# A change to a kernel

A Trainium2 kernel in raw Bass. Each change is traced through the code before it is run; then its result is given, and at the end why.

## The inputs

From the reference program:

~~~python
D_MODEL = 1024
BATCH = 1
SEQ = 256
DEPTH = 4
DEC_BATCH = 8
DEC_SEQ = 1
PAST_LEN = 256
PAGE_SIZE = 128
N_MIXERS = 3
N_LAYERS_A = (DEPTH + 2) // 3
N_LAYERS_B = (DEPTH + 1) // 3
N_LAYERS_C = DEPTH // 3
EPS = 1e-6
A_CHUNK = 128
A_HALF = 3 * D_MODEL
A_GROUPS = 8
A_GROUP_DIM = A_HALF // A_GROUPS
GLA_HEADS = 4
GLA_DK = D_MODEL // 2 // GLA_HEADS
GLA_DV = D_MODEL // GLA_HEADS
GLA_GATE_RANK = 16
GLA_GATE_NORM = 16.0
GLA_CHUNK = 64
GLA_PROJ = 2 * GLA_HEADS * GLA_DK + 2 * GLA_HEADS * GLA_DV + GLA_GATE_RANK
MOBA_HEADS = 16
MOBA_DH = D_MODEL // MOBA_HEADS
MOBA_BLOCK = 256
MOBA_TOPK = 3
MOBA_QBLK = 8
REL_BUCKETS = 32
REL_MAX_DIST = 128
D_FF = -(-8 * D_MODEL // (3 * 256)) * 256
kernel_name = "interleaved_sgu_gla_moba_decoder_step"
~~~

The reference program's inputs, by name, type and shape:

~~~text
x_prompt: float32 [1, 256, 1024]
x_sample: float32 [8, 1, 1024]
cache_k: float32 [1, 20, 128, 16, 64]
cache_v: float32 [1, 20, 128, 16, 64]
page_table: int32 [8, 2]
state_gla: float32 [1, 8, 4, 128, 256]
norm_mix: float32 [4, 1024]
norm_ffn: float32 [4, 1024]
norm_final: float32 [1024]
w_in_a: float32 [2, 1024, 6144]
ln_a_g: float32 [2, 3072]
ln_a_b: float32 [2, 3072]
w_s_a: float32 [2, 8, 128, 128]
b_s_a: float32 [2, 8, 128]
w_out_a: float32 [2, 3072, 1024]
w_in_b: float32 [1, 1024, 3088]
w_gate_b: float32 [1, 16, 512]
b_gate_b: float32 [1, 512]
gn_b: float32 [1, 256]
w_out_b: float32 [1, 1024, 1024]
w_in_c: float32 [1, 1024, 3072]
w_out_c: float32 [1, 1024, 1024]
rel_bias: float32 [32, 16]
w_up: float32 [4, 1024, 5632]
w_down: float32 [4, 2816, 1024]
~~~

## The kernel

This version passes the check below. Parts that the changes do not touch are left out, as marked.

~~~python
from contextlib import ExitStack
import concourse.bass as bass
from concourse import mybir
import numpy as np
F32 = mybir.dt.float32
F32R = mybir.dt.float32r
I32 = mybir.dt.int32
ALU = mybir.AluOpType
ACT = mybir.ActivationFunctionType
AX = mybir.AxisListType
P = 128
D = 1024
# ... lines 13 to 28 left out
MH, DH = 16, 64
NPAGES = 2
NPOOL = NSAMP * NPAGES * 5 // 4
# ... lines 32 to 41 left out
PAGE_SLOTS = 4
NORM_STEPS = 4
SQ_STEPS = 2 * DC + 1
def need(eng, sem, value):
    if not isinstance(value, int) or value > 0:
        eng.wait_ge(sem, value)
def run_loop(eng, start, end, body, peel=False):
    if peel:
        body(start, True)
        start += 1
    if end - start == 1:
        body(start, False)
    elif start < end:
        with eng.Fori(start, end) as i:
            body(i, False)
def cut(i, size):
    return slice(i * size, (i + 1) * size) if isinstance(i, int) else bass.ds(i * size, size)
def one(i):
    return slice(i, i + 1) if isinstance(i, int) else bass.ds(i, 1)
# ... lines 61 to 71 left out
    def wait(self, eng, name):
        eng.wait_ge(self.sem, self.number[name])
# ... lines 74 to 95 left out
def build(nc, A):
    ph = make_plan()
    with ExitStack() as ctx:
# ... lines 99 to 105 left out
        def sb(name, shape, dt=F32):
            size = int(np.prod(shape[1:])) * 4
# ... lines 108 to 132 left out
        head_of = sb("head_of", [P, MH])
# ... lines 134 to 136 left out
        table = sb("table", [1, NSAMP * NPAGES], I32)
# ... lines 138 to 153 left out
        TAIL = DC * TOK * 4
# ... lines 155 to 194 left out
        strip = over("strip", "acth", TAIL, [P, MH, 2 * P])
        pages = over("pages", "actl", TAIL, [P, PAGE_SLOTS, D])
        q_row = over("q_row", "acth", 0, [P, 2, D])
        prod = over("prod", "actl", 0, [P, 2, D])
        relb = over("relb", "gs", 0, [BUCKETS, NSAMP, MH])
        of_strip = over("of_strip", "gs", 512, [BUCKETS, STRIP + 1])
        rows = over("rows", "gs", 2048, [MH, STRIP + 1])
        of_past = over("of_past", "sqsum", 0, [BUCKETS, SEQ + 1])
        sc = over("sc", "sq", 0, [P, NPAGES, P])
# ... lines 204 to 212 left out
        sp_tok = over("sp_tok", "xh", 5408, [P, NPAGES, NSAMP, 2 * MH])
        scratch = nc.dram_tensor("bias_by_distance", [MH, STRIP + 1], F32)
# ... lines 215 to 225 left out
        sq_done = sem("sq_done")
        ss_done = sem("ss_done")
# ... lines 228 to 266 left out
        keys_landed = [sem(f"keys_landed{s}") for s in range(PAGE_SLOTS)]
        values_landed = [sem(f"values_landed{s}") for s in range(PAGE_SLOTS)]
        bias_landed = sem("bias_landed")
        q_landed = [sem(f"q_landed{b}") for b in range(2)]
# ... lines 271 to 299 left out
        def stream(sp, name):
            pieces, step, n = pieces_of(name)
            base, per = ph[name]["piece"], len(pieces)
            def body(i, shift, between=None):
                for t, (w, c, k, col) in enumerate(pieces):
                    need(sp, w_lo, 2 * per * i + 2 * (base + t - SLOTS + 1))
                    at = i * step + (col + shift)
                    columns = slice(at, at + PW) if isinstance(at, int) else bass.ds(at, PW)
                    sp.dma_start(raw[:, t % SLOTS, 0:k, :], w[:, c:c + k, columns])\
                        .then_inc(raw_landed[t % SLOTS], 16)
                    if between is not None:
                        sp_keys(sp, between + per * i + t)
            if name[0] == "out" and name[1] % 3:
                body(0, 0, ph[name]["piece"] - ph[("in", 2)]["piece"] if name[1] == 2 else None)
                (sp_states if name[1] == 1 else sp_pages)(sp)
                body(1, 0)
            elif name == ("in", 2):
                for i in range(n):
                    body(i, 0, 0)
            elif name[0] == "in" and name[1] % 3 == 0:
                run_loop(sp, 0, n // 2, lambda i, f: body(i, HALF), peel=base == 0)
                run_loop(sp, n // 2, n, lambda i, f: body(i, -HALF))
            else:
                run_loop(sp, 0, n, lambda i, f: body(i, 0))
        def split_hi(act, landed, used, slot, half, k):
            act.wait_ge(raw_landed[slot], landed)
            need(act, mm_done, used)
            side = slice(half * P, half * P + P)
            act.activation(whi[:, slot, 0:k, side], raw[:, slot, 0:k, side], ACT.Copy)\
                .then_inc(w_hi, 1)
        def split_lo(dve, number, slot, half, k):
            dve.wait_ge(w_hi, number)
            side = slice(half * P, half * P + P)
            dve.tensor_tensor(wlo[:, slot, 0:k, side], raw[:, slot, 0:k, side],
                              whi[:, slot, 0:k, side].bitcast(F32), ALU.subtract)\
                .then_inc(w_lo, 1)
        def split_next(eng, name, i, t, half, last=False):
# ... lines 337 to 343 left out
            if eng is nc.vector:
# ... lines 345 to 348 left out
        def tile_mms(pe, bank, slot, half, chunks, rh, rl, c0, depth):
            side = slice(half * P, half * P + P)
            for c in chunks:
                pe.matmul(bank[:, 0:TOK], whi[:, slot, c, side], rh[:, c0 + c, :],
                          start=(c0 + c == 0), stop=False)
                pe.matmul(bank[:, 0:TOK], whi[:, slot, c, side], rl[:, c0 + c, :],
                          start=False, stop=False)
                mm = pe.matmul(bank[:, 0:TOK], wlo[:, slot, c, side], rh[:, c0 + c, :],
                               start=False, stop=(c0 + c == depth - 1))
            return mm
        def sum_squares(pe, norm):
# ... lines 360 to 367 left out
            need(pe, rms_done, norm)
            pe.matmul(SS[:, 0:TOK], ones[:, 0:P], sqsum[:, :], start=True, stop=True)\
                .then_inc(ss_done, 1)
        def turn_tile(pe, turn, func, j):
            pe.wait_ge(func_done, func + 1)
            need(pe, unturned, 2 * (turn - 1))
# ... lines 374 to 378 left out
        def pe_project(pe, name, start, end, turns_from=None, new_norm=None):
# ... lines 380 to 386 left out
            def body(i, first):
                for t in range(2):
                    for half in range(2):
                        pe.wait_ge(w_lo, 4 * i + (2 * (p0 + t) + half + 1))
                        j = 2 * t + half
                        need(pe, bank_read, t0 + 4 * i + j - BANKS + 1)
                        if first and new_norm is not None and j == 0:
                            for c in range(DC):
                                pe.wait_ge(xl_done, DC * new_norm + c + 1)
                                mm = tile_mms(pe, ps[j], t, half, [c], xh, xl, 0, DC)
                        else:
                            mm = tile_mms(pe, ps[j], t, half, range(KC), xh, xl, 0, DC)
                        mm.then_inc(mm_done, 1)
                        if first and new_norm is not None and j == 0:
                            sum_squares(pe, new_norm)
                        if turns_from is not None and not (first and j == 0):
                            turn(i, j - 1)
            run_loop(pe, start, end, body, peel=turns_from is not None or new_norm is not None)
            if turns_from is not None:
                turn(end - 1, BANKS - 1)
        def pe_out(pe, name):
# ... lines 408 to 412 left out
            def body(i, first):
                for t, (_, c0, k, _) in enumerate(pieces):
                    panel = t // (per // 2)
                    for half in range(2):
                        pe.wait_ge(w_lo, 2 * per * i + (2 * (at["piece"] + t) + half + 1))
                        j = 2 * panel + half
                        if c0 == 0:
                            need(pe, bank_read, at["tile"] + 4 * i + j - BANKS + 1)
                        if first and panel == 0 and half == 0:
                            for c in range(k):
                                pe.wait_ge(al_done, acts["act"] + c0 + c + 1)
                                mm = tile_mms(pe, ps[j], t % SLOTS, half, [c], acth, actl, c0, depth)
                        else:
                            mm = tile_mms(pe, ps[j], t % SLOTS, half, range(k), acth, actl, c0, depth)
                        mm.then_inc(mm_done, 1)
            run_loop(pe, 0, steps, body, peel=True)
# ... lines 429 to 433 left out
        def new_chunk_vector(dve, norm, gain, m, j, tile, tile_wait, add):
# ... lines 435 to 440 left out
            if norm is None:
                return
            need(dve, xl_done, DC * norm + m - 1)
            dve.wait_ge(bank_read, tile + 1)
            dve.tensor_scalar(xg[:, j % 2, :], chunk(x, m),
                              cols[:, one(m + gain)], None, ALU.mult).then_inc(gained, 1)
# ... lines 447 to 461 left out
        def vector_out(dve, name):
# ... lines 463 to 465 left out
            def body(i, last):
                for t in range(per):
                    for half in range(2):
                        whole = t % (per // 2) == per // 2 - 1
                        j = 2 * (t // (per // 2)) + half
                        if whole:
                            new_chunk_vector(dve, norm, gain_of(name), 4 * i + j, j,
                                             at["tile"] + 4 * i + j,
                                             (mm_done, mm_value(name, i, j)), True)
                        if half == 0:
                            split_next(dve, name, i, t, half, last)
                        if whole and norm is not None:
                            new_chunk_lo(dve, norm, 4 * i + j, j)
                        if half == 1:
                            split_next(dve, name, i, t, half, last)
            if norm is None:
                body(0, False)
                body(1, True)
            else:
                run_loop(dve, 0, 2, lambda i, f: body(i, False))
        def scalar_out(act, name):
            at = ph[name]
            per = len(pieces_of(name)[0])
            def body(i, last):
                for t in range(per):
                    for half in range(2):
                        if half == 0:
                            split_next(act, name, i, t, half, last)
                        if has_norm(name) and t % (per // 2) == per // 2 - 1:
                            j = 2 * (t // (per // 2)) + half
                            new_chunk_scalar(act, at["norm"], 4 * i + j, j)
                        if half == 1:
                            split_next(act, name, i, t, half, last)
            if not has_norm(name):
                body(0, False)
                body(1, True)
            else:
                run_loop(act, 0, 2, lambda i, f: body(i, False))
        def pool_squares(pool, name):
# ... lines 505 to 507 left out
            need(pool, ss_done, norm)
            pool.memset(sqsum[:, :], 0.0).then_inc(sq_done, 1)
            for_tiles = at["tile"]
            def body(m, first):
                pool.wait_ge(bank_read, m + (for_tiles + 1))
                pool.tensor_tensor(sq[:, :], chunk(x, m), chunk(x, m), ALU.mult)\
                    .then_inc(sq_done, 1)
                pool.wait_ge(sq_done, 2 * m + (base + 2))
                pool.tensor_tensor(sqsum[:, :], sqsum[:, :], sq[:, :], ALU.add).then_inc(sq_done, 1)
                pool.wait_ge(sq_done, 2 * m + (base + 3))
            run_loop(pool, 0, DC, body)
        def scalar_rms(act, norm):
            act.wait_ge(ss_done, norm + 1)
            need(act, rinv_done, norm)
# ... lines 522 to 527 left out
        def vector_up(dve, layer):
# ... lines 529 to 536 left out
            def body(i, first):
                if first:
                    vector_rinv(dve, at["norm"] - 1)
                for j in range(2):
                    need(dve, func_done, f0 + 2 * i + j - 1)
                    dve.wait_ge(mm_done, mm_value(name, i, j))
                    dve.tensor_tensor(tbuf[:, j, :], ps[j][:, 0:TOK], rinv[:, :], ALU.mult)\
                        .then_inc(bank_read, 1)
                    split_next(dve, name, i, 0, j)
                for j in range(2):
                    dve.wait_ge(func_done, f0 + 2 * i + j + 1)
                    dve.tensor_tensor(gs[:, j, :], gbuf[:, j, :], rinv[:, :], ALU.mult)\
                        .then_inc(gs_done, 1)
                for j in range(2):
                    dve.wait_ge(gs_done, g0 + 2 * i + j + 1)
                    dve.wait_ge(mm_done, mm_value(name, i, 2 + j))
                    need(dve, al_done, a0 + 2 * i + j - 1)
                    dve.tensor_tensor(abuf[:, j, :], ps[2 + j][:, 0:TOK], gs[:, j, :], ALU.mult)\
                        .then_inc(bank_read, 1)
                    if j == 1:
                        act_lo(i, 0)
                    split_next(dve, name, i, 1, j)
                act_lo(i, 1)
            run_loop(dve, 0, FC // 2, body, peel=True)
        def scalar_up(act, layer):
# ... lines 562 to 564 left out
            def body(i, first):
                if first:
                    scalar_rms(act, at["norm"] - 1)
                for j in range(2):
                    split_next(act, name, i, 0, j)
                    act.wait_ge(bank_read, t0 + 4 * i + j + 1)
                    if not first:
                        act.wait_ge(gs_done, g0 + 2 * i + j - 1)
                    act.activation(gbuf[:, j, :], tbuf[:, j, :], ACT.Silu).then_inc(func_done, 1)
                for j in range(2):
                    split_next(act, name, i, 1, j)
                    act.wait_ge(bank_read, t0 + 4 * i + 2 + j + 1)
                    act.activation(chunk(acth, 2 * i + j), abuf[:, j, :], ACT.Copy)\
                        .then_inc(ah_done, 1)
            run_loop(act, 0, FC // 2, body, peel=True)
# ... lines 580 to 594 left out
            act.dma_start(own[:, :], A["c_own"]).then_inc(const_landed, 16)
            act.dma_start(head_of[:, :], A["c_head_of"]).then_inc(const_landed, 16)
            act.dma_start(table[:, :], A["page_table"].rearrange("(o b) n -> o (b n)", o=1))\
                .then_inc(table_landed, 16)
        def pe_load(pe):
            pe.wait_ge(const_landed, 64)
            pe.wait_ge(cols_landed, 64)
            pe.transpose(TURN[0][:, 0:70], col_rows[:, :], ident[0:70, 0:70]).then_inc(cols_turned, 1)
            pe.wait_ge(in_landed, 32)
            for m in range(DC):
                need(pe, bank_read, m - BANKS + 1)
                bank = ps[m % BANKS]
                for b in range(NBLK):
                    pe.transpose(bank[:, b * P:(b + 1) * P], xin[:, b, m * P:(m + 1) * P], ident[:, :])
                pe.transpose(bank[:, SEQ:TOK], xin[0:NSAMP, NBLK, m * P:(m + 1) * P],
                             ident[0:NSAMP, 0:NSAMP]).then_inc(tile_made, 1)
        def vector_load(dve):
            dve.memset(eps[:, :], EPS).then_inc(ones_done, 1)
            dve.memset(ones[:, :], 1.0).then_inc(ones_done, 1)
            for half in range(2):
                split_lo(dve, half + 1, 0, half, KC)
            dve.wait_ge(cols_turned, 1)
            dve.tensor_copy(cols[:, :], TURN[0][:, 0:70]).then_inc(cols_done, 1)
            dve.wait_ge(cols_done, 1)
            for m in range(DC):
                new_chunk_vector(dve, 0, 0, m, m, m, (tile_made, m + 1), False)
                if m:
                    new_chunk_lo(dve, 0, m - 1, m - 1)
            new_chunk_lo(dve, 0, DC - 1, DC - 1)
            for half in range(2):
                split_lo(dve, half + 3, 1, half, KC)
        def scalar_load(act):
            for half in range(2):
                split_hi(act, 16, 0, 0, half, KC)
            for m in range(DC):
                new_chunk_scalar(act, 0, m, m)
                act.activation(x_sq[:, m, :], x[:, m, :], ACT.Square).then_inc(x_sq_done, 1)
            for half in range(2):
                split_hi(act, 16, 0, 1, half, KC)
        def vector_in(dve, name, start, end, whole=False, stats_of=None, norm_v=False,
                      sum_keys=False, first_of_phase=False):
            at = ph[name]
            def body(i, first):
                for t in range(2):
                    if first and first_of_phase and t == 0:
                        vector_rinv(dve, at["norm"] - 1)
                    for j in (2 * t, 2 * t + 1):
                        dve.wait_ge(mm_done, mm_value(name, i, j))
                        out = chunk(feat, 4 * i + j) if whole else tbuf[:, j, :]
                        if not whole:
                            need(dve, func_done, at["func"] + 4 * i + j - BANKS + 1)
                        dve.tensor_tensor(out, ps[j][:, 0:TOK], rinv[:, :], ALU.mult)\
                            .then_inc(bank_read, 1)
                        split_next(dve, name, i, t, j % 2)
# ... lines 649 to 660 stand in the diff
            dve.wait_ge(unturned, 8 * i + (2 * ph[name]["turn"] + 8))
            for b in range(NBLK + 1):
                src = vt[:, b, cut(i, 4 * P)] if b < NBLK else vts[:, cut(i, 4 * P)]
                n = P if b < NBLK else NSAMP
                dve.bn_stats(stats[0:n, b, one(i), :].rearrange("p a s -> p (a s)"), src)\
                    .then_inc(stats_done, 1)
        def scalar_in(act, name, start, end, func, turns=False, into_feat=None, reads_feat=False,
                      norm_v=False, first_of_phase=False):
            at = ph[name]
            partial = name[1] % 3 == 1
            def finish_turn(i, j):
                step = i + (-start)
                q = 4 * step + (at["turn"] + j)
                act.wait_ge(turned, q + 1)
                m = 4 * step + j
                if partial:
                    prompts, samples = v_tok, vs_tok
                else:
                    prompts, samples = vt, vts
                bank = TURN[j % 2]
                act.activation(prompts[:, :, cut(m, P)],
                               bank[:, 0:SEQ].rearrange("p (b t) -> p b t", b=NBLK), ACT.Copy)\
                    .then_inc(unturned, 1)
                act.activation(samples[:, cut(m, P)], bank[0:NSAMP, SEQ:SEQ + P], ACT.Copy)\
                    .then_inc(unturned, 1)
            def body(i, first):
                for t in range(2):
                    if first and first_of_phase and t == 0:
                        scalar_rms(act, at["norm"] - 1)
                    for j in (2 * t, 2 * t + 1):
                        split_next(act, name, i, t, j % 2)
                        if func is None:
                            continue
                        act.wait_ge(bank_read, at["tile"] + 4 * i + j + 1)
                        src = chunk(feat, 4 * i + j) if reads_feat else tbuf[:, j, :]
                        if turns:
                            need(act, turned, 4 * (i + (-start)) + (at["turn"] + j - BANKS + 1))
                            out = gbuf[:, j, :]
                        else:
                            out = chunk(feat, 4 * i + (j + into_feat))
                        act.activation(out, src, func).then_inc(func_done, 1)
                        if turns and not (first and j == 0):
                            finish_turn(i, j - 1)
                    if norm_v and t == 0:
                        scalar_norm_v(act, i + (-start))
            if turns and name[1]:
                act.wait_ge(stored, 16 * (0, 1, 2, 6)[name[1]])
            run_loop(act, start, end, body, peel=turns or first_of_phase)
            if turns:
                finish_turn(end - 1, BANKS - 1)
        def sgu_number(layer):
            return layer // 3
        def pool_sgu(pool, layer):
            s = sgu_number(layer)
            at = ph[("in", layer)]
            need(pool, tile_made, 1) if layer == 0 else pool.wait_ge(mm_done, 2 * at["piece"])
# ... lines 717 to 741 left out
            pool.tensor_scalar(v, v, moments[0:NSAMP, NBLK, 0:1], lninv[0:NSAMP, NBLK:NBLK + 1],
                               ALU.subtract, ALU.mult).then_inc(samples_normed, 1)
            pool.wait_ge(samples_normed, n + 1)
            pool.tensor_tensor(v, v, ln_gain[0:NSAMP, :], ALU.mult).then_inc(samples_normed, 1)
# ... lines 746 to 749 left out
        def vector_moments(dve, layer):
# ... lines 751 to 760 left out
            for b in range(NBLK + 1):
                n = P if b < NBLK else NSAMP
                dve.wait_ge(lninv_done, (NBLK + 1) * s + b + 1)
                dve.scalar_tensor_tensor(out=lnshift[0:n, b:b + 1], in0=moments[0:n, b, 0:1],
                                         scalar=-1.0, in1=lninv[0:n, b:b + 1], op0=ALU.mult,
                                         op1=ALU.mult).then_inc(lnshift_done, 1)
            dve.wait_ge(ln_landed, 32 * (s + 1))
            dve.wait_ge(w00_landed, 16 * (s + 1))
            dve.tensor_tensor(ws_diag[:, :, :],
                              ident[0:NSAMP, 0:NSAMP].unsqueeze(1).broadcast_to([NSAMP, GROUPS, NSAMP]),
                              w00[:, :].unsqueeze(2).broadcast_to([NSAMP, GROUPS, NSAMP]), ALU.mult)\
# ... lines 772 to 777 left out
        def vector_norm_v(dve, s, step):
# ... lines 779 to 781 left out
            for n, (row, op) in enumerate(((ln_gain, ALU.mult), (ln_bias, ALU.add))):
# ... lines 783 to 795 left out
        def pe_sgu(pe, layer):
# ... lines 797 to 806 left out
            for c in range(HC):
                g = c // GC
                bank = ps[c % BANKS]
                side = slice(c * P, (c + 1) * P)
                need(pe, bank_read, at["tile"] + c - BANKS + 1)
# ... lines 812 to 818 left out
        def vector_sgu(dve, layer):
# ... lines 820 to 827 left out
            for c in range(HC):
# ... lines 829 to 837 left out
                dve.tensor_tensor(mixbuf[:, j, :], mixbuf[:, j, :], feat[:, c, :], ALU.mult)\
# ... lines 839 to 841 left out
        def scalar_sgu(act, layer):
# ... lines 843 to 851 left out
            def body(i, first):
                for j in range(BANKS):
                    act.wait_ge(mixed, 4 * i + (HC * s + j + 1))
                    act.activation(chunk(acth, 4 * i + j), mixbuf[:, j, :], ACT.Copy)\
                        .then_inc(ah_done, 1)
            run_loop(act, 0, HC // BANKS, body)
# ... lines 858 to 867 left out
        def vector_final(dve):
            base = made_before(DEPTH - 1) + HC
            for m in range(DC):
                dve.wait_ge(tile_made, base + m + 1)
                bank = ps[m % BANKS]
                side = slice(m * P, (m + 1) * P)
# ... lines 874 to 885 left out
            for b in range(NBLK + 1):
# ... lines 887 to 889 left out
                dve.scalar_tensor_tensor(out=yout[0:n, b, :], in0=ytok[0:n, b, :],
                                         scalar=small[0:n, 8 + b:9 + b], in1=gain_fin[0:n, :],
                                         op0=ALU.mult, op1=ALU.mult).then_inc(y_done, 1)
# ... lines 893 to 960 left out
        def pe_gla(pe):
# ... lines 962 to 1000 left out
            for i in range(DC):
# ... lines 1002 to 1007 left out
                h, side = i // 2, slice(i * P, (i + 1) * P)
# ... lines 1009 to 1032 left out
        def scores(pe, banks, k, q, name):
            for h in range(GH):
                for b in range(NBLK):
                    at = (h % 2) * SEQ + b * P
                    side = slice(b * P, (b + 1) * P)
# ... lines 1038 to 1040 left out
        def vector_gate(dve):
            did, wt = gla_v.did, gla_t.wait
            wt(dve, "gl")
            did(dve.tensor_tensor(gl[:, :], ps[7][0:RANK, 0:TOK], rinv[0:RANK, :], ALU.mult), "gl")
# ... lines 1045 to 1050 left out
            did(dve.tensor_scalar(zt[:, :, :], zt[:, :, :], 0.0, 1.0 / GATE_NORM, ALU.min, ALU.mult),
# ... lines 1052 to 1054 left out
            did(dve.scalar_tensor_tensor(out=loga[:, :, :], in0=loga[:, :, :],
                                         scalar=-1.0 / GATE_NORM, in1=zt[:, :, :], op0=ALU.mult,
# ... lines 1057 to 1059 left out
            for h in range(GH):
                did(dve.tensor_tensor_scan(cum[:, h, :], ones[:, 0:SEQ], loga[:, h, 0:SEQ], 0.0,
                                           ALU.mult, ALU.add), f"cum{h}")
# ... lines 1063 to 1071 left out
        def vector_gla(dve):
# ... lines 1073 to 1083 left out
            for lv, m in enumerate(LEVELS):
# ... lines 1085 to 1095 left out
                did(dve.tensor_tensor(halves_of(qf, m)[:, :, 1, :], halves_of(qc, m)[:, :, 1, :],
                                      halves_of(decay[lv % 2], m)[:, :, 1, :], ALU.mult), f"qf{lv}")
# ... lines 1098 to 1104 left out
                for h in range(GH):
                    gla_s.wait(dve, f"sm{lv}_{h}")
                    did(dve.scalar_tensor_tensor(
                        out=states[:, lv % 4, h, :], in0=v_row[:, lv % 2, h * DV:(h + 1) * DV],
                        scalar=feat[:, GH + h, SEQ + lv:SEQ + lv + 1], in1=states[:, lv % 4, h, :],
                        op0=ALU.mult, op1=ALU.add), f"sn{lv}_{h}")
# ... lines 1111 to 1123 left out
            for i in range(DC):
# ... lines 1125 to 1130 left out
                need(dve, al_done, G0["act"] + i - 1)
                did(dve.scalar_tensor_tensor(out=feat[:, DC + i, :], in0=feat[:, DC + i, :],
                                             scalar=cols[:, 68 + i % 2:69 + i % 2],
                                             in1=head_std[:, i // 2, :], op0=ALU.mult, op1=ALU.mult),
                    f"og{i}")
                gla_v.wait(dve, f"og{i}")
                dve.tensor_tensor(abuf[:, i % 2, :], feat[:, DC + i, :], feat[:, 2 * DC + i, :],
                                  ALU.mult).then_inc(a_done, 1)
# ... lines 1139 to 1221 left out
        def pool_gla(pool):
# ... lines 1223 to 1231 left out
            for lv in range(-1, len(LEVELS)):
                if lv < LV[-1]:
# ... lines 1234 to 1237 left out
                    if n == 1:
                        ws(pool, "edk")
                        ws(pool, "kc")
                        did(pool.tensor_tensor(kd[:, :, :], kc[:, :, :], decay[1][:, :, :],
                                               ALU.mult), "kd")
# ... lines 1243 to 1247 left out
                if lv >= 0:
# ... lines 1249 to 1254 left out
                    did(pool.tensor_tensor(halves_of(kf, m)[:, :, 0, :], halves_of(kc, m)[:, :, 0, :],
                                           halves_of(decay[lv % 2], m)[:, :, 0, :], ALU.mult),
# ... lines 1257 to 1260 left out
        def sp_states(sp):
# ... lines 1262 to 1284 left out
            for slot in range(4):
                sp.wait_ge(state_stored[slot], 32)
        M0, IN2 = ph[("mix", 2)], ph[("in", 2)]
        NPG = NSAMP * NPAGES
        MP = MH // 2
        SUMS_FROM, SUMS = 3, 4
        SUMS_LEFT = NPG - SUMS * (3 * DC // 4 - SUMS_FROM)
        extras = {0: ["bs"], 2: ["sl", "sln", "smx"], 3: ["sri", "spn", "own"], 4: ["np"]}
        moba_v = Steps(sem("moba_vector"),
                       ["rows", "rowneg", "spz", "nk", "z0", "z1"]
                       + [n for k in range(MP + 5) for n in (
                           ([f"ri{k - 1}", f"na{k - 1}", f"nb{k - 1}"] if 1 <= k <= MP else [])
                           + ([f"oc{k - 3}"] if 3 <= k < MP + 3 else [])
                           + ([f"la{k}", f"lb{k}", f"mxa{k}", f"mxb{k}"] if k < MP else [])
                           + extras.get(k, [])
                           + ([f"lo{k - 5}"] if k >= 5 else []))]
                       + ["ext", "os"])
        moba_s = Steps(sem("moba_scalar"),
                       [n for k in range(MP + 4) for n in (
                           ([f"{n}{k}_{e}" for n in ("ea", "eb") for e in range(2)] if k < MP else [])
                           + ([f"pt{k - 1}"] if 1 <= k <= MP else [])
                           + {2: ["sex"], 3: ["spt0", "spt1"]}.get(k, [])
                           + ([f"hi{k - 4}"] if k >= 4 else []))])
        moba_t = Steps(sem("moba_tensor"),
                       ["rows"] + [n for k in range(MP + 4) for n in (
                           ([f"s{k}"] if k < MP else []) + ([f"pv{k - 4}"] if k >= 4 else [])
                           + ([f"t{k - 1}"] if 1 <= k <= MP else [])
                           + ([f"o{k - 2}"] if 2 <= k < MP + 2 else [])
                           + {0: ["bs", "zn"], 2: ["sct"], 3: ["spt", "pnt"]}.get(k, []))]
                       + ["os"])
        keys_multiplied = sem("keys_multiplied")
        keys_summed = sem("keys_summed")
        SB, ACC, MISC, TB, OB = allps[:, 0:2, :], allps[:, 2:4, :], ps[4], allps[:, 5:7, :], ps[7]
        BLOCKS = ((0, SEQ), (SEQ, SEQ + P))
        def load_page(eng, n):
            page = n % NPG
            cache = A["cache_k"] if n < NPG else A["cache_v"]
            number = eng.value_load(table[0:1, page:page + 1], min_val=0, max_val=NPOOL - 1)
            eng.dma_start(pages[:, n % PAGE_SLOTS, :], cache[0][bass.ds(number, 1), :, :, :]
                          .rearrange("a p h d -> p (a h d)"))\
                .then_inc((keys_landed if n < NPG else values_landed)[n % PAGE_SLOTS], 16)
        def by_key(g, n):
            last = strip[:, 2 * g:2 * g + 2, n - 1:n]
            return bass.AP(tensor=last.tensor, offset=last.offset,
                           ap=[last.ap[0], last.ap[1], [-1, n]])
        def pool_moba(pool):
            pool.wait_ge(mm_done, 2 * IN2["piece"])
            pool.wait_ge(ss_done, IN2["norm"])
            for b in range(NSAMP):
                pool.dma_start(relb[:, b, :], A["rel_bias"]).then_inc(bias_landed, 16)
            pool.dma_start(of_strip[:, 0:STRIP], A["c_of_strip"]).then_inc(bias_landed, 16)
            pool.dma_start(of_past[:, :], A["c_of_past"]).then_inc(bias_landed, 16)
            pool.wait_ge(unturned, 2 * (IN2["turn"] + DC))
            pool.dma_start(q_scratch.ap(), vts[:, 0:D]).then_inc(scratch_landed, 16)
            pool.wait_ge(scratch_landed, 16)
            for b in range(2):
                pool.dma_start(q_row[:, b, :], q_scratch.ap()[b:b + 1, :].broadcast_to([P, D]))\
# ... lines 1342 to 1353 stand in the diff
                        .then_inc(scratch_landed, 16)
                if n == 3:
                    pool.wait_ge(scratch_landed, 32)
                    shifted = bass.AP(tensor=scratch.ap().tensor, offset=0,
                                      ap=[[1, P], [STRIP + 1, MH], [1, 2 * P]])
                    pool.dma_start(strip[:, :, :], shifted).then_inc(strip_landed, 16)
                if n % NPAGES == NPAGES - 1 and b + 2 < NSAMP:
# ... lines 1361 to 1366 stand in the diff
                      vt[:, :, at:at + D])
                store(pool, A[name + "_sample"][0].rearrange("b o h d -> (b o) (h d)"),
                      vts[:, at:at + D])
        def sp_keys(sp, piece):
            if piece == 3:
                sp.wait_ge(table_landed, 16)
                sp.wait_ge(mm_done, 2 * IN2["piece"])
                for n in range(PAGE_SLOTS):
                    load_page(sp, n)
            if piece >= 9:
                for n in (2 * piece - 14, 2 * piece - 13):
                    sp.wait_ge(keys_multiplied, n - PAGE_SLOTS + 1)
                    load_page(sp, n)
        def sp_pages(sp):
            sp.wait_ge(table_landed, 16)
            for n in range(NPG - 2, 2 * NPG):
                page = n - NPG
                if page < 0:
                    sp.wait_ge(keys_multiplied, n - PAGE_SLOTS + 1)
                elif page < PAGE_SLOTS:
                    sp.wait_ge(keys_multiplied, n - PAGE_SLOTS + 1)
                else:
                    moba_t.wait(sp, f"pv{(page - PAGE_SLOTS) // NPAGES}")
                load_page(sp, n)
        def pe_rows(pe):
            pe.wait_ge(bias_landed, 16 * (NSAMP + 2))
            moba_t.did(pe.matmul(ps[7][0:MH, 0:STRIP], relb[:, 0, :], of_strip[:, 0:STRIP],
                                 start=True, stop=True), "rows")
        def vector_rows(dve):
            moba_t.wait(dve, "rows")
# ... lines 1397 to 1402 stand in the diff
                .then_inc(keys_summed, 1)
        def pe_moba(pe):
            did, wv, ws = moba_t.did, moba_v.wait, moba_s.wait
            pe.wait_ge(bank_read, M0["tile"])
            for k in range(MP + 4):
                if k < MP:
                    if k:
                        wv(pe, f"lb{k - 1}")
                    for e in range(2):
                        r = slice(DH * e, DH * e + DH)
                        pe.matmul(SB[:, e, 0:SEQ], feat[r, k, P:SEQ], feat[r, DC + k, 0:SEQ],
                                  start=True, stop=True, skip_group_check=True)
                        mm = pe.matmul(SB[:, e, SEQ:SEQ + P], feat[r, k, 0:P], feat[r, DC + k, 0:P],
                                       start=True, stop=True, skip_group_check=True)
                    did(mm, f"s{k}")
                if k >= 4:
                    b = k - 4
                    if b == 0:
                        wv(pe, "np")
                        ws(pe, "spt1")
                        for e in range(2):
                            pe.matmul(ACC[:, e, :], new_p[:, :],
                                      vts[:, 2 * D + e * 512:2 * D + (e + 1) * 512], start=True,
                                      stop=False, skip_group_check=True)
                    r = slice(32 * (b // 2), 32 * (b // 2) + 32)
                    for pg in range(NPAGES):
                        n = NPAGES * b + pg
                        pe.wait_ge(values_landed[n % PAGE_SLOTS], 16 * (n // PAGE_SLOTS + 1))
                        for e in range(2):
                            mm = pe.matmul(ACC[r, e, :], sp_tok[:, pg, b, :],
                                           pages[:, n % PAGE_SLOTS, e * 512:(e + 1) * 512],
                                           start=False, stop=(b % 2 == 1 and pg == NPAGES - 1),
                                           skip_group_check=True,
                                           tile_position=(0, 32 * (b // 2)))
                    did(mm, f"pv{b}")
                if 1 <= k <= MP:
                    g = k - 1
                    wv(pe, f"nb{g}")
                    if g:
                        ws(pe, f"pt{g - 1}")
                    for e in range(2):
                        for t in range(3):
                            mm = pe.transpose(TB[:, e, t * P:(t + 1) * P],
                                              logit[:, g % 2, e, t * P:(t + 1) * P], ident[:, :])
                    did(mm, f"t{g}")
                if 2 <= k < MP + 2:
                    g = k - 2
                    ws(pe, f"pt{g}")
                    if g == 0:
                        pe.wait_ge(unturned, 2 * (IN2["turn"] + 3 * DC))
                    if g:
                        wv(pe, f"oc{g - 1}")
                    for e in range(2):
                        h, r = 2 * g + e, slice(DH * e, DH * e + DH)
# ... lines 1457 to 1465 left out
                if k == 0:
                    did(pe.matmul(MISC[:, 0:SEQ + 1], relb[:, :, :].rearrange("p b h -> p (b h)"),
                                  of_past[:, :], start=True, stop=True, skip_group_check=True), "bs")
# ... lines 1469 to 1471 left out
                if k == 2:
                    wv(pe, "bs")
                    pe.wait_ge(keys_summed, NPG)
                    for pg in range(NPAGES):
                        mm = pe.transpose(MISC[:, pg * P:(pg + 1) * P], sc[:, pg, :], ident[:, :])
                    did(mm, "sct")
                if k == 3:
                    wv(pe, "spn")
                    for pg in range(NPAGES):
# ... lines 1481 to 1490 left out
        def vector_moba(dve):
            did, wt, ws = moba_v.did, moba_t.wait, moba_s.wait
# ... lines 1493 to 1495 left out
            did(dve.tensor_tensor(new_qk[:, :, :], feat[:, 0:DC, SEQ:TOK], feat[:, DC:2 * DC, SEQ:TOK],
                                  ALU.mult), "nk")
            moba_v.wait(dve, "nk")
            for e in range(2):
                did(dve.tensor_scalar(new_z[:, :, :, e], new_qk[:, :, :].rearrange("p c b -> p b c"),
                                      halves[:, e:e + 1], None, ALU.mult), f"z{e}")
            dve.wait_ge(strip_landed, 16)
            for k in range(MP + 5):
                if 1 <= k <= MP:
# ... lines 1505 to 1508 left out
                    for n, (lo, hi) in enumerate(BLOCKS):
                        inverse = softs[:, i, 2, n, :].unsqueeze(2).broadcast_to([P, 2, hi - lo])
                        did(dve.tensor_tensor(logit[:, i, :, lo:hi], logit[:, i, :, lo:hi], inverse,
                                              ALU.mult), f"n{'ab'[n]}{g}")
# ... lines 1513 to 1516 left out
                if k < MP:
# ... lines 1518 to 1521 left out
                    for n, (lo, hi) in enumerate(BLOCKS):
                        did(dve.scalar_tensor_tensor(
                            out=logit[:, i, :, lo:hi], in0=SB[:, :, lo:hi], scalar=scale,
                            in1=by_key(k, hi - lo), op0=ALU.mult, op1=ALU.add), f"l{'ab'[n]}{k}")
# ... lines 1526 to 1529 left out
                if k == 0:
                    wt(dve, "zn")
                    did(dve.tensor_copy(sbias[:, :], MISC[:, 0:SEQ + 1]), "bs")
                if k < 2:
                    left = -(-SUMS_LEFT // 2)
                    for n in range(NPG)[NPG - SUMS_LEFT:][k * left:(k + 1) * left]:
                        b = n // NPAGES
                        vector_sum_keys(dve, n, n % 2, slice(b * MH, (b + 1) * MH), n % NPAGES)
                if k == 2:
                    wt(dve, "sct")
                    did(dve.scalar_tensor_tensor(
                        out=slog[:, 0:SEQ], in0=MISC[:, 0:SEQ], scalar=scale, in1=sbias[:, 0:SEQ],
                        op0=ALU.mult, op1=ALU.add), "sl")
                    did(dve.scalar_tensor_tensor(
                        out=slog[:, SEQ:SEQ + 1], in0=MISC[:, 384:385], scalar=scale,
                        in1=sbias[:, SEQ:SEQ + 1], op0=ALU.mult, op1=ALU.add), "sln")
# ... lines 1546 to 1548 left out
                if k == 3:
# ... lines 1550 to 1552 left out
                    did(dve.tensor_scalar(slog[:, :], slog[:, :], small[:, 2:3], None, ALU.mult),
                        "spn")
                    moba_v.wait(dve, "spn")
                    did(dve.tensor_scalar(new_own[:, :], own[:, :], slog[:, SEQ:SEQ + 1], None,
                                          ALU.mult), "own")
# ... lines 1558 to 1566 left out
            did(dve.tensor_tensor(ext[:, :].rearrange("p (h d) -> p h d", h=MH),
                                  ACC[:, :, :].rearrange("p e (h d) -> p (e h) d", d=DH),
                                  head_of[:, :].unsqueeze(2).broadcast_to([P, MH, DH]), ALU.mult),
# ... lines 1570 to 1576 left out
        def scalar_moba(act):
            did, wt, wv = moba_s.did, moba_t.wait, moba_v.wait
            for k in range(MP + 4):
# ... lines 1580 to 1598 left out
                if k == 3:
                    wt(act, "pnt")
                    for e in range(2):
                        did(act.activation(
                            sp_tok[:, :, e::2, MH * e:MH * e + MH],
                            MISC[:, 0:SEQ].rearrange("p (g b e h) -> p g b e h", g=NPAGES, e=2, h=MH)
# ... lines 1605 to 1639 left out
        def _(act):
            scalar_setup(act)
            scalar_load(act)
            for layer in range(DEPTH):
                name = ("in", layer)
                if layer % 3 == 0:
                    scalar_in(act, name, 0, 6, ACT.Gelu, turns=True, first_of_phase=True)
# ... lines 1647 to 1650 left out
                elif layer % 3 == 1:
                    scalar_rank(act)
                    scalar_in(act, name, 0, 2, None, first_of_phase=True)
# ... lines 1654 to 1658 left out
                else:
                    scalar_in(act, name, 0, 6, ACT.Copy, turns=True, reads_feat=True,
                              first_of_phase=True)
# ... lines 1662 to 1692 left out
        def _(dve):
            vector_load(dve)
            for layer in range(DEPTH):
                name = ("in", layer)
                if layer % 3 == 0:
                    vector_in(dve, name, 0, 6, stats_of=True, first_of_phase=True)
# ... lines 1699 to 1702 left out
                elif layer % 3 == 1:
                    vector_rank(dve)
                    vector_in(dve, name, 0, 2, whole=True, first_of_phase=True)
# ... lines 1706 to 1708 left out
                else:
                    vector_in(dve, name, 0, SUMS_FROM, whole=True, first_of_phase=True)
                    vector_rows(dve)
                    vector_in(dve, name, SUMS_FROM, 6, whole=True, sum_keys=True)
# ... lines 1713 to 1717 left out
def _constants():
# ... lines 1719 to 1729 left out
    return {
        "c_ident": np.eye(P, dtype=f),
        "c_halves": (np.arange(P)[:, None] // DH == np.arange(2)[None]).astype(f),
        "c_own": (np.arange(P)[:, None] // MH == np.arange(NSAMP)[None]).astype(f),
        "c_head_of": (np.arange(P)[:, None] % MH == np.arange(MH)[None]).astype(f),
# ... lines 1735 to 1742 left out
_OUTS = [("y_prompt", (1, SEQ, D)), ("y_sample", (NSAMP, 1, D)),
         ("k_new_prompt", (1, 1, SEQ, MH, DH)), ("v_new_prompt", (1, 1, SEQ, MH, DH)),
         ("k_new_sample", (1, NSAMP, 1, MH, DH)), ("v_new_sample", (1, NSAMP, 1, MH, DH)),
# ... lines 1746 to 1762 left out
~~~

## The check

Each version is built for the chip and then run in the instruction-level simulator with its race detector on. The run must end, and the outputs must be finite and agree with the reference within bounds. A version can fail by a data race, a semaphore race, a deadlock, NaN or inf, wrong values, a read of memory that it has not written, or a refusal by the build. The simulator fills memory that was never written with NaN and refuses most reads of bytes that still belong to an earlier tile.

## Change 1, to the kernel above

~~~diff
--- before.py
+++ after.py
@@ -649,12 +649,16 @@
                         if sum_keys:
                             at_b = MH * NPAGES * (i + (-start)) + MH * (j // 2)
                             vector_sum_keys(dve, SUMS * (i + (-start)) + j, j % 2,
-                                            bass.ds(at_b, MH), j % NPAGES)
+                                            slice(at_b, at_b + MH), j % NPAGES)
                     if norm_v and t == 1:
                         vector_norm_v(dve, sgu_number(name[1]), i + (-start))
                     if stats_of is not None and t == 0 and not first:
                         vector_stats(dve, name, i + (-1))
-            run_loop(dve, start, end, body, peel=first_of_phase or stats_of is not None)
+            if sum_keys:
+                for i in range(start, end):
+                    body(i, False)
+            else:
+                run_loop(dve, start, end, body, peel=first_of_phase or stats_of is not None)
             if stats_of is not None:
                 vector_stats(dve, name, end - 1)
         def vector_stats(dve, name, i):
@@ -1342,12 +1346,6 @@
                     .then_inc(q_landed[b], 16)
             for n in range(NPG):
                 b = n // NPAGES
-                pool.wait_ge(q_landed[b % 2], 16 * (b // 2 + 1))
-                pool.wait_ge(keys_landed[n % PAGE_SLOTS], 16 * (n // PAGE_SLOTS + 1))
-                if n >= 2:
-                    pool.wait_ge(keys_summed, n - 1)
-                pool.tensor_tensor(prod[:, n % 2, :], pages[:, n % PAGE_SLOTS, :],
-                                   q_row[:, b % 2, :], ALU.mult).then_inc(keys_multiplied, 1)
                 if n == 0:
                     moba_v.wait(pool, "rowneg")
                     pool.dma_start(scratch.ap()[:, 0:STRIP], rows[:, 0:STRIP])\
@@ -1361,6 +1359,7 @@
                     pool.wait_ge(keys_multiplied, n + 1)
                     pool.dma_start(q_row[:, b % 2, :], q_scratch.ap()[b + 2:b + 3, :]
                                    .broadcast_to([P, D])).then_inc(q_landed[b % 2], 16)
+            moba_t.wait(pool, "bs")
             pool.wait_ge(unturned, 2 * (IN2["turn"] + 3 * DC))
             for name, at in (("k_new", D), ("v_new", 2 * D)):
                 store(pool, A[name + "_prompt"][0, 0].rearrange("(b p) h d -> p b (h d)", p=P),
@@ -1397,6 +1396,12 @@
             moba_v.did(dve.tensor_copy(rows[:, P - 1:STRIP], ps[7][0:MH, P - 1:STRIP]), "rows")
             moba_v.did(dve.memset(rows[:, 0:P - 1], NEG), "rowneg")
         def vector_sum_keys(dve, n, slot, column, page):
+            b = n // NPAGES
+            dve.wait_ge(q_landed[b % 2], 16 * (b // 2 + 1))
+            dve.wait_ge(keys_landed[n % PAGE_SLOTS], 16 * (n // PAGE_SLOTS + 1))
+            need(dve, keys_summed, n - 1)
+            dve.tensor_tensor(prod[:, slot, :], pages[:, n % PAGE_SLOTS, :], q_row[:, b % 2, :],
+                              ALU.mult).then_inc(keys_multiplied, 1)
             dve.wait_ge(keys_multiplied, n + 1)
             dve.tensor_reduce(sc[:, page, column], prod[:, slot, :]
                               .rearrange("p (h d) -> p h d", h=MH), AX.X, ALU.add)\
~~~

### Trace

1. The hunks in order.
   - `vector_in`: the `sum_keys` column becomes `slice(at_b, at_b + MH)`, and the `sum_keys` call is unrolled with integer `i` in place of `run_loop`. It touches `sc` indices.
   - `pool_moba` loop: the waits on `q_landed`, `keys_landed` and `keys_summed` go, with the multiply into `prod` that increments `keys_multiplied`.
   - `pool_moba` tail: adds `moba_t.wait(pool, "bs")`.
   - `vector_sum_keys`: gains those three waits and the multiply, on the Vector engine.

2. Unrolled indices. `SUMS_FROM` is 3 and the end is 6, so `i` is 3, 4, 5 and `n = 4*(i-3)+j` covers 0 to 11. For `i=3, j=0`: `at_b` is 0, slot 0, page 0. For `i=4, j=1`: n=5, b=2, `at_b` is 32, page 1. For `i=5, j=3`: n=11, b=5, `at_b = 64+16 = 80`, page 1. Each equals `b*MH`, and the last slice, 80 to 96, lies within the 128 columns of `sc`. Slot `j % 2` equals `n % 2`. Integers are needed now, because `keys_landed[n % PAGE_SLOTS]` indexes a Python list, and the unrolling supplies them. `NPG` is 16 and `SUMS_LEFT` is 16-4*3=4, so `vector_moba` does 12 and 13 at k=0 and 14 and 15 at k=1, with `slice(b * MH, (b + 1) * MH)`. Every n occurs once, in order. The body of `split_next` is left out, but peeled loops elsewhere already give it integer steps.

3. Can the Vector engine wait for a page that SP cannot load until the Vector engine goes on? The transfer depth `SLOTS` is left out; two pieces per step and the two preloaded slots point to 2. On that reading the split at step i, piece t prepares piece 2i+t+2.
   - Pages 0 to 3 are loaded after piece 3, before step 3, and need no multiply.
   - After piece 9, SP waits for counts 1 and 2 to load pages 4 and 5. Piece 9 itself is already issued, so the step 3 split of piece 9 is served. Multiplies 0 to 3 then run on pages 0 to 3.
   - Step 4, j=0 splits piece 10, which SP issues after those two counts. n=4 uses page 4. `sp_keys(10)` wants counts 3 and 4, present from step 3, so pages 6 and 7 follow. Piece 11, split at j=2, comes next. `sp_keys(11)` wants 5 and 6, from n=4 and n=5.
   - Step 5, j=0 splits piece 12, issued once counts 5 and 6 are there. n=8 and n=9 use pages 8 and 9. Piece 13 follows `sp_keys(12)`, which wants 7 and 8, given in step 4. n=10 and n=11 find their pages.
   - `sp_keys(13)` wants 9 and 10, and loads pages 12 and 13 for k=0. `sp_pages` wants 11 and 12 for pages 14 and 15, both given by then.

   Every count SP wants comes from a multiply earlier than the one that needs the page. The order is acyclic.

4. Query rows. The initial `q_row` loads for b=0 and b=1 follow `unturned >= 2*(turn+DC)`, that is 8 turned tiles. Tile 7 is turned by `finish_turn(i, -1)` in step 2, which does not depend on step 3. Pool then waits for `rowneg` at n=0, and `vector_rows` runs before step 3. At n=1 Pool waits for `keys_multiplied >= 2` and reloads slot 0 with b=2. On the Vector engine n=4 wants `q_landed[0] >= 32`: it needs only multiplies 0 and 1. In the middle, n=10 (b=5) wants `q_landed[1] >= 48`, whose reload is at Pool n=7 after count 8. Last, n=14 (b=7) wants `q_landed[1] >= 64`, issued at Pool n=11 after count 12. Pool's n=3 strip transfer comes before its own wait for count 4 and needs only `scratch_landed`. No cycle appears here either.

5. Overwrites on the Vector engine. Program order alone does not make a dependent pair safe: the Trainium skill's Vector engine page reports stale reads between consecutive Vector operations without a semaphore. Here `dve.wait_ge(keys_multiplied, n + 1)` stands between the multiply and the reduce that reads `prod`. Reuse of a `prod` slot by multiply n is held by `need(dve, keys_summed, n - 1)`, which means reduce n-2 has finished: for n=2 it is 1, for n=15 it is 14. Page slots that hold a key page are refilled by SP only after `keys_multiplied >= n-3`, meaning that the multiply on page n-4 has completed, and `q_row` after `keys_multiplied, n + 1`. For the value page 16, count 13 covers the multiply of page 12. These waits close the buffers in both directions.

6. Semaphore ownership. `keys_multiplied` is now incremented only by the Vector engine, in sequence. Each `keys_landed` slot and each `q_landed` slot has one transfer in flight: the next is issued only after a multiply which itself followed the wait on the previous one. The DMA page of the Trainium skill warns that two transfers in flight on one semaphore can satisfy a wait early; that case does not arise.

7. First write of `prod` and first use of `q_row` after aliasing. `prod` lies at `actl` offset 0, previously read by matmuls of the layer 1 output. Step 3 of the Vector engine has waited on `mm_done` for layer 2 tiles, which complete after those matmuls. At the end, `q_row` and `prod` are overwritten by `hi` and `lo`. The exact waits of `hi` and `lo` are left out, but `sct` needs `keys_summed` of 16, the Vector engine waits for `sct` at k=2, and `lo0` stands at k=5 while `oc0`, listed for k=3, precedes `hi0` at k=4. The ordering formerly ran through Pool's multiply and the same reduces, so nothing here loses an edge that is visible.

8. What did the removed Pool waits protect later? Pool previously could not leave the loop before `keys_summed >= 14`, reached at k=0 of `vector_moba`, behind `zn`. Afterwards `pool_squares` does `pool.memset(sqsum[:, :], 0.0)`, and `of_past` aliases `sqsum`, read by the `bs` matmul. Without a wait that would be a race. The added `moba_t.wait(pool, "bs")` closes it; `"bs"` is in the `moba_t` step list. `sq`, under `sc`, is written only after `bank_read` of the output tiles, which come after `sct`. `bs` depends on no Pool store, so the wait cannot block itself. Other aliases on left-out lines cannot be examined; `of_past` takes 1028 bytes, and a buffer of TOK floats leaves little room.

9. Operand legality. The multiply has SBUF fp32 operands of 128 partitions by 1024, all starting at partition 0, so the start-quadrant hazard of two SBUF inputs is absent. No new memory is allocated.

10. Weighing. No fault was met. The riskiest new dependence is the Vector engine waiting for pages whose loads wait on its own multiplies, closed by `sp.wait_ge(keys_multiplied, n - PAGE_SLOTS + 1)` always wanting earlier counts; next comes `sqsum`, closed by the `bs` wait. The forecast is that the version passes, with residual doubt over left-out aliases and split lines.

Verdict before the run: it passes the check (chance of passing: 88 in 100).

### Result

The version passed the check. It also gave the right result on a Trainium2 chip.

## Why change 1 passed

A near version failed with a data race:

~~~text
RaceCondition: Single-core race (core 0)
WRITE(sqsum_62) without proper synchronization with prior op READ(of_past_134) which is PE instruction #6715, but this WRITE is only synchronized with PE instructions through #6710.
Prior Instruction I-8756 :  PE Matmult out=[dt.float32@banks_set+2048:[[4096, 128], [1, 257]]] in=[dt.float32@of_past_134_set:[[257, 32], [1, 257]], dt.float32@relb_131_set:[[128, 32], [1, 128]]] start_tensor_calc=True stop_tensor_calc=True tile_size=(32, 128) tile_position=(0, 0)  update:S[moba_tensor]++1
Current Instruction I-1542 :  PL Memset wait:S[ss_done]>=5 out=[dt.float32@sqsum_62_set:[[264, 128], [1, 264]]] mode=Const constant=0  update:S[sq_done]++1
~~~

From that version to this one:

~~~diff
--- before.py
+++ after.py
@@ -1360,4 +1360,5 @@
                     pool.dma_start(q_row[:, b % 2, :], q_scratch.ap()[b + 2:b + 3, :]
                                    .broadcast_to([P, D])).then_inc(q_landed[b % 2], 16)
+            moba_t.wait(pool, "bs")
             pool.wait_ge(unturned, 2 * (IN2["turn"] + 3 * DC))
             for name, at in (("k_new", D), ("v_new", 2 * D)):
~~~

The easiest break is on the Pool queue, and it comes from the removal. `of_past = over("of_past", "sqsum", 0, [BUCKETS, SEQ + 1])` shares bytes with `sqsum`, and the PE matmul named `"bs"` reads `of_past`. Pool later runs `pool.memset(sqsum[:, :], 0.0)`.

In the kernel before the change, Pool's last trip, n = 15, waited for `keys_summed` of 14. Reduces 12 and 13 run at k = 0 of `vector_moba`, after `wt(dve, "zn")`, and `"zn"` follows `"bs"` in the `moba_t` list. The memset was thus ordered by a wait that directly guards the reuse of a `prod` slot. The change takes that wait from Pool. What remains, such as `keys_multiplied` of 12 at n = 11, `unturned` and `ss_done`, does not cover the matmul.

The near version lacks only `moba_t.wait(pool, "bs")`. Its message names exactly this pair: the memset `I-1542`, waiting on `ss_done` of 5, against the matmul `I-8756`, PE instruction #6715, when Pool was synchronized only through #6710. The added line waits for the step that this matmul increments on `moba_tensor`. The rule, that a write must be ordered after an earlier read of the same bytes, comes from the message; the aliasing comes from the code.

The trace in hindsight. The forecast was right. Step 8 decided it: it found the `sqsum` alias, the lost edge through `keys_summed >= 14` behind `zn`, and the added wait. The recount agrees: n - 1 is 14 for n = 15, and `of_past` takes 257 × 4 = 1028 bytes against 264 × 4 = 1056 for `sqsum`, as the message prints them.

Step 3 rested on a guess that `SLOTS` is 2, step 7 on left-out waits of `hi` and `lo`, and step 2 on an unseen `split_next`. The completed check settles, for this version in the simulator, the doubts about deadlock and about races on other aliases. The chip run shows a right result there.

To carry over. When work and its waits move off an engine's queue, list what that engine does later to aliased buffers, and check that each such write still waits for the earlier readers, including those that a removed wait covered only by transitivity.
